# A change to a kernel

A Trainium2 kernel in raw Bass. Each change is traced through the code before it is run; then its result is given, and at the end why.

## The inputs

From the reference program:

~~~python
D_MODEL = 1024
BATCH = 1
SEQ = 512
DEPTH = 2
DEC_BATCH = 8
DEC_SEQ = 16
PAST_LEN = 1024
CHUNK = 64
N_MIXERS = 2
N_GLA_LAYERS = (DEPTH + 1) // 2
N_GDN_LAYERS = DEPTH // 2
DEEPNORM_ALPHA = (2.0 * DEPTH) ** 0.25
DEEPNORM_BETA = (8.0 * DEPTH) ** -0.25
LN_EPS = 1e-5
RMS_EPS = 1e-6
L2_EPS = 1e-6
FFN_RES = 0.5
GLA_HEADS = 4
GLA_DK = D_MODEL // 2 // GLA_HEADS
GLA_DV = D_MODEL // GLA_HEADS
GLA_GATE_RANK = 16
GLA_GATE_TAU = 16.0
GLA_QK_W = GLA_HEADS * GLA_DK
GLA_V_W = GLA_HEADS * GLA_DV
GLA_IN = 2 * GLA_QK_W + 2 * GLA_V_W
GDN_HEAD_DIM = 128
GDN_QK_HEADS = D_MODEL // GDN_HEAD_DIM
GDN_V_HEADS = 2 * GDN_QK_HEADS
GDN_KEY_W = GDN_QK_HEADS * GDN_HEAD_DIM
GDN_VAL_W = GDN_V_HEADS * GDN_HEAD_DIM
GDN_CONV = 4
GDN_CONV_DIM = 2 * GDN_KEY_W + GDN_VAL_W
GDN_IN = GDN_CONV_DIM + GDN_VAL_W + 2 * GDN_V_HEADS
D_FF = ((8 * D_MODEL // 3 + 127) // 128) * 128
kernel_name = 'hybrid_gla_gdn_macaron_stream_step'
~~~

The reference program's inputs, by name, type and shape:

~~~text
x_prompt: float32 [1, 512, 1024]
x_sample: float32 [8, 16, 1024]
state_gla: float32 [8, 1, 4, 128, 256]
state_gdn: float32 [8, 1, 16, 128, 128]
state_gdn_conv: float32 [8, 1, 3, 4096]
ln_g: float32 [2, 3, 1024]
ln_b: float32 [2, 3, 1024]
ffn1_w_gu: float32 [2, 1024, 5632]
ffn1_w_d: float32 [2, 2816, 1024]
ffn2_w_gu: float32 [2, 1024, 5632]
ffn2_w_d: float32 [2, 2816, 1024]
gla_w_in: float32 [1, 1024, 3072]
gla_w_a1: float32 [1, 1024, 16]
gla_w_a2: float32 [1, 16, 512]
gla_b_a: float32 [1, 512]
gla_norm_g: float32 [1, 256]
gla_w_o: float32 [1, 1024, 1024]
gdn_w_in: float32 [1, 1024, 6176]
gdn_conv_w: float32 [1, 4, 4096]
gdn_a_log: float32 [1, 16]
gdn_dt_bias: float32 [1, 16]
gdn_norm_g: float32 [1, 128]
gdn_w_o: float32 [1, 2048, 1024]
~~~

## The kernel

This version passes the check below. Parts that the changes do not touch are left out, as marked.

~~~python
from contextlib import ExitStack
import numpy as np
import concourse.bass as bass
from concourse import mybir
F32 = mybir.dt.float32
F32R = mybir.dt.float32r
U32 = mybir.dt.uint32
ALU = mybir.AluOpType
ACT = mybir.ActivationFunctionType
P = 128
D = 1024
KT = D // P
SEQ = 512
STREAMS, SLEN = 8, 16
TOK = SEQ + STREAMS * SLEN
TT = TOK // P
HALF = TOK // 2
# ... lines 18 to 39 left out
PLAN = [("ffn", 0), ("gla", 0), ("ffn", 1), ("ffn", 2), ("gdn", 0), ("ffn", 3)]
CH_FFN = 2 * FT + len(GROUPS) * KT
CH_GLA = GLA_HEADS * 6 + KT
CH_GDN = 2 * (GDN_KH // 2 * 6 + KT)
N_CHUNKS = sum({"ffn": CH_FFN, "gla": CH_GLA, "gdn": CH_GDN}[kind] for kind, _ in PLAN)
# ... lines 45 to 62 left out
    for at, n in ((C_L128, P), (C_L64, GLA_CHUNK), (C_L16, SLEN)):
# ... lines 64 to 80 left out
def build(nc, wstream, x_in, consts, ln_cols, w_a1, w_a2, b_a, norm_cols, w_ab, a_dt, conv_w, hist_in,
          gla_s, gdn_s, y_out, gla_p_out, gdn_p_out, hist_out, gla_s_out, gdn_s_out):
    with ExitStack() as ctx:
        def sb(name, shape, dt=F32):
            return ctx.enter_context(nc.sbuf_tensor(name, shape, dt))
        x = sb("x", [P, KT, TOK])
        xh = sb("xh", [P, KT, TOK], F32R)
        xl = sb("xl", [P, KT, TOK], F32R)
        hh = sb("hh", [P, 8, TOK], F32R)
        hl = sb("hl", [P, 8, TOK], F32R)
        raw = sb("raw", [P, 2, D])
# ... lines 92 to 103 left out
        work = sb("work", [P, 16384])
        gem = ctx.enter_context(nc.psum_tensor("gem", [P, 2, 2, 512], F32))
        msc = ctx.enter_context(nc.psum_tensor("msc", [P, 4, 512], F32))
        def view(at, *shape):
            n = int(np.prod(shape))
            v = work[:, at:at + n]
            if len(shape) == 1:
                return v
            names = "abcd"[:len(shape)]
            return v.rearrange(f"p ({' '.join(names)}) -> p {' '.join(names)}",
                               **{k: s for k, s in zip(names[1:], shape[1:])})
        def const(at, n=P):
            return cs[:, at:at + n]
        ident, ones = const(C_ID), const(C_ONES)
        ident_r, neg_r = cr[:, 0, :], (cr[:, 1, :], cr[:, 2, :])
        neg_in = view(16 * TOK, 2 * P)
        def over_tiles(m, n):
            return m.unsqueeze(1).broadcast_to([P, n, P])
        class Signal:
            def __init__(self, name, per=1, by=1, before=0):
                self.sem = ctx.enter_context(nc.semaphore(name))
                self.per, self.by = per, by
                self.before = before
            def at(self, step, j=0):
                return (number(step) * self.per + (j + 1 + self.before)) * self.by
        class Tile:
            def __init__(self, b, per, i, j):
                self.n = i * per + (b + j)
                self.half = i * (per // 2) + (b + j) // 2
        def tile(b, per, i, j):
            return b + per * i + j if isinstance(i, int) else Tile(b, per, i, j)
        def number(T):
            return T.n if isinstance(T, Tile) else T
        def half(T):
            return T // 2 if isinstance(T, int) else T.half
        loaded = [Signal("chunk_loaded_even", by=16), Signal("chunk_loaded_odd", by=16)]
        hi_ready = Signal("chunk_hi_ready")
        lo_ready = Signal("chunk_lo_ready")
# ... lines 142 to 160 stand in the diff
        N_IN = 4
        def tail_start(ph):
            n = PLAN.index(ph) + 1
            return (base[PLAN[n]] if n < len(PLAN) else N_CHUNKS) - KT
        def by_k(ap):
            return ap.rearrange("p (k n) -> p k n", k=KT)
        spare = {}
        for ph in PLAN:
            for e in range(2):
                cols = slice(HALF + e * P, HALF + (e + 1) * P)
                for c in (tail_start(ph) + 2 + e, tail_start(ph) + 6 + e):
                    spare[c] = (xh[:, :, cols], xl[:, :, cols])
                if ph != PLAN[0]:
                    top = slice(8 * TOK - (2 - e) * D, 8 * TOK - (1 - e) * D)
                    spare[base[ph] + 2 + e] = tuple(by_k(v[:].rearrange("p k n -> p (k n)")[:, top]) for v in (hh, hl))
        def hi_slot(c):
            return spare[c][0] if c in spare else by_k(wh[:, c % 2, :])
        def lo_slot(c):
            return spare[c][1] if c in spare else by_k(wl[:, c % 2, :])
        def pe_tile(pe, T, par, kts, rh, rl, before=None, k0=0):
            if T >= 2:
                pe.wait_ge(evacuated[par].sem, evacuated[par].at(half(T) - 1))
            pe.wait_ge(lo_ready.sem, lo_ready.at(T))
            for k in range(k0, kts):
                if before:
                    before(k)
                w_hi, w_lo = hi_slot(T)[:, k, :], lo_slot(T)[:, k, :]
                for n, (w, r) in enumerate(((w_hi, rh), (w_hi, rl), (w_lo, rh))):
                    for s in range(2):
                        mm = pe.matmul(gem[:, par, s, 0:HALF], w, r[:, k, s * HALF:(s + 1) * HALF],
                                       start=(k == 0 and n == 0), stop=(k == kts - 1 and n == 2))
            mm.then_inc(tile_done.sem, tile_done.by)
        def slot(par):
            return gem[:, par, :, 0:HALF]
        def halves(ap):
            return ap.rearrange("p (s n) -> p s n", s=2)
        def cast_chunk(act, c, after):
            act.wait_ge(loaded[c % 2].sem, loaded[c % 2].at(c // 2))
            act.wait_ge(tile_done.sem, tile_done.at(after))
            act.copy(hi_slot(c), by_k(raw[:, c % 2, :])).then_inc(hi_ready.sem, hi_ready.by)
        front_of = {base[ph] + j: j for ph in PLAN[1:] for j in range(4)}
        def act_split(act, T, par):
            if isinstance(T, int) and T in front_of:
                if front_of[T] < 2:
                    cast_chunk(act, T + 4, T)
                return
            nxt = half(T) + 1
            act.wait_ge(loaded[par].sem, loaded[par].at(nxt))
            if not (isinstance(T, int) and T < 0):
                act.wait_ge(tile_done.sem, tile_done.at(T))
            act.copy(wh[:, par, :], raw[:, par, :]).then_inc(hi_ready.sem, hi_ready.by)
        def loop(eng, n, body, peel=0):
            for i in range(peel):
                body(i)
            with eng.Fori(peel, n) as i:
                body(i)
# ... lines 217 to 228 stand in the diff
                    T = tile(first, 2, i, par)
                    pool.wait_ge(hi_ready.sem, hi_ready.at(T))
                    pool.tensor_tensor(wl[:, par, :], raw[:, par, :], wh[:, par, :].bitcast(F32),
                                              ALU.subtract)\
                       .then_inc(lo_ready.sem, lo_ready.by)
            loop(pool, (end - first) // 2, body)
        gate = view(0, TOK)
        hid = view(TOK, TOK)
        hid_hi = Signal("hidden_hi_ready")
        hid_lo = Signal("hidden_lo_ready")
        def ffn_parts(occ):
            b, f0 = base["ffn", occ], 0
            for g, n in enumerate(GROUPS):
                yield g, n, occ * FT + f0, b, b + 2 * n
                b += 2 * n + KT
                f0 += n
        def pe_ffn(pe, occ):
            for g, n, f0, b_up, b_down in ffn_parts(occ):
                def up(i):
                    if g == 0 and i == 0:
                        return pe_first_pair(pe, "ffn", occ)
                    for par in range(2):
                        pe_tile(pe, tile(b_up, 2, i, par), par, KT, xh, xl)
                in_line(n, up)
                def need(k):
                    if k == 0:
                        pe.wait_ge(hid_lo.sem, hid_lo.at(f0 + n - 2))
                    if k == n - 1:
                        pe.wait_ge(hid_lo.sem, hid_lo.at(f0 + n - 1))
                def down(i):
                    for par in range(2):
                        pe_tile(pe, tile(b_down, 2, i, par), par, n, hh, hl, before=need)
                if g < len(GROUPS) - 1:
                    in_line(KT // 2, down)
                else:
                    pe_tail(pe, ("ffn", occ), n, need)
        def act_ffn(act, occ):
            for g, n, f0, b_up, b_down in ffn_parts(occ):
                def up(i):
                    T = tile(b_up, 2, i, 0)
                    act.wait_ge(tile_done.sem, tile_done.at(T))
                    act_split(act, T, 0)
# ... lines 271 to 273 left out
                    act_split(act, tile(b_up, 2, i, 1), 1)
                loop(act, n, up, peel=0 if g else 2 if occ else 1)
                def down(i):
                    for par in range(2):
                        act_split(act, tile(b_down, 2, i, par), par)
# ... lines 279 to 282 left out
        def dve_ffn(dve, occ):
            for g, n, f0, b_up, b_down in ffn_parts(occ):
                def up(i):
                    T = tile(b_up, 2, i, 1)
                    dve.wait_ge(evacuated[0].sem, evacuated[0].at(half(T)))
                    dve.wait_ge(tile_done.sem, tile_done.at(T))
# ... lines 289 to 303 left out
        spread = view(5 * TOK, 2, HALF)
        centre = [view(10 * TOK, KT, HALF), view(6 * TOK, KT, HALF)]
        squares_ps = msc[:, 2:4, 0:HALF]
        LN_K = ((0, 1), (1, 2), (2, 4), (4, 6), (6, 8))
        LN_G = [g for g, (a, e) in enumerate(LN_K) for _ in range(a, e)]
        tail_half = Signal("tail_first_half_done", per=4)
        tail_evac = Signal("tail_first_half_evacuated", per=4)
        sum_ready = Signal("z_sum_ready", per=10)
        sqs_ready = Signal("z_square_sum_ready", per=10)
        sq_ready = Signal("z_square_ready", per=12)
        mean_mm = Signal("ln_mean_multiplied", per=2)
        stat_mm = Signal("ln_square_multiplied", per=2)
        mean_sq = Signal("ln_mean_squared", per=2)
        var_ready = Signal("ln_variance_ready", per=2)
        eps_ready = Signal("ln_variance_guarded", per=2)
        std_ready = Signal("ln_std_ready", per=2)
        rstd_ready = Signal("ln_rstd_ready", per=2)
        centred = Signal("ln_tiles_centred", per=2 * len(LN_K))
        normed = Signal("ln_tiles_normed", per=2 * len(LN_K))
        xh_ready = Signal("x_hi_ready", per=2 * KT)
        xl_ready = Signal("x_lo_ready", per=2 * KT)
        x_ready = [Signal("x_first_half_ready", per=KT), Signal("x_second_half_ready", per=KT)]
        def in_half(s):
            return slice(s * HALF, (s + 1) * HALF)
        def mean_bank(s):
            return msc[:, 2 * s, 0:HALF]
        def rstd_bank(s):
            return msc[:, 2 * s + 1, 0:HALF]
        def dve_down(dve, b_down, scale):
            def body(i):
                for par in range(2):
                    T = tile(b_down, 2, i, par)
                    xt = x[:, i * 2 + par, :]
                    dve.wait_ge(tile_done.sem, tile_done.at(T))
# ... lines 338 to 340 left out
        def pe_tail(pe, ph, kts, need):
            L, T0 = LN_OF[ph], tail_start(ph)
            early = ph[0] != "ffn"
            if early:
                pe_tile_parts(pe, T0 + 1, 1, range(EARLY), rh=hh, rl=hl)
            for m in range(4):
                pe_tile(pe, T0 + m, m % 2, kts, hh, hl, before=need, k0=EARLY if early and m < 2 else 0)
            for s in range(2):
                for j in range(4):
                    T = T0 + 4 + j
                    if s == 0:
                        pe.wait_ge(evacuated[j % 2].sem, evacuated[j % 2].at(half(T0 + 2 + j % 2)))
                        pe.wait_ge(lo_ready.sem, lo_ready.at(T))
                    else:
                        pe.wait_ge(tail_evac.sem, tail_evac.at(L, j))
                    for k in range(kts):
                        if s == 1 and j == 0 and k == 4:
                            pe_ln_sums(pe, ph, 0)
                        w_hi, w_lo = hi_slot(T)[:, k, :], lo_slot(T)[:, k, :]
                        for n, (w, r) in enumerate(((w_hi, hh), (w_hi, hl), (w_lo, hh))):
                            mm = pe.matmul(gem[:, j % 2, j // 2, 0:HALF], w, r[:, k, in_half(s)],
# ... lines 362 to 364 left out
                    else:
                        mm.then_inc(tile_done.sem, tile_done.by)
# ... lines 367 to 383 left out
        def act_tail(act, ph):
# ... lines 385 to 395 left out
            def square(s, j):
# ... lines 397 to 400 left out
                if j < 3:
                    act.wait_ge(sqs_ready.sem, sqs_ready.at(L, 3 + 3 * s + j))
                    out = msc[:, 2 + s, 0:HALF]
# ... lines 404 to 413 left out
            def hi(s, k):
# ... lines 415 to 417 left out
                act.activation(xh[:, k, in_half(s)], centre[s][:, k, :], ACT.Identity, scale=lnc[:, L, 0, k:k + 1],
# ... lines 419 to 464 left out
        def dve_tail(dve, ph, scale):
            L, T0 = LN_OF[ph], tail_start(ph)
            more = ph != PLAN[-1]
            for m in range(4):
                par, xt = m % 2, x[:, m, :]
                dve.wait_ge(tile_done.sem, tile_done.at(T0 + m))
# ... lines 471 to 484 left out
            def take(s, j):
# ... lines 486 to 488 left out
                else:
                    dve.wait_ge(tile_done.sem, tile_done.at(T0 + 4 + j))
                ins = dve.scalar_tensor_tensor(out=xt, in0=xt, scalar=scale, in1=gem[:, j % 2, j // 2, 0:HALF],
# ... lines 492 to 504 left out
            def add_square(s, j):
                dve.wait_ge(sq_ready.sem, sq_ready.at(L, 4 + 4 * s + j))
                dve.wait_ge(sqs_ready.sem, sqs_ready.at(L, 3 + 3 * s + j))
                dve.tensor_tensor(zsqs[:, in_half(s)], zsqs[:, in_half(s)], msc[:, 2 + s, 0:HALF], ALU.add)\
                   .then_inc(sqs_ready.sem, sqs_ready.by)
            def less_mean(s, g):
                a, e = LN_K[g]
                dve.wait_ge(mean_sq.sem, mean_sq.at(L, s))
                dve.scalar_tensor_tensor(out=centre[s][:, a:e, :],
                                         in0=mean_bank(s).unsqueeze(1).broadcast_to([P, e - a, HALF]), scalar=-1.0 / D,
# ... lines 515 to 528 left out
            def by_rstd(s, g):
# ... lines 530 to 532 left out
                dve.tensor_tensor(centre[s][:, a:e, :], centre[s][:, a:e, :],
                                  rstd_bank(s).unsqueeze(1).broadcast_to([P, e - a, HALF]), ALU.mult)\
# ... lines 535 to 566 left out
            less_mean(0, 4)
            by_rstd(0, 4)
            less_mean(1, 0)
            less_mean(1, 1)
            variance(1)
            less_mean(1, 2)
            inverse_root(1)
            by_rstd(1, 0)
            by_rstd(1, 1)
            full(0)
            full(1)
            by_rstd(1, 2)
            full(2)
            full(3)
            less_mean(1, 3)
            by_rstd(1, 3)
            full(4)
            full(5)
            less_mean(1, 4)
            by_rstd(1, 4)
            full(6)
            full(7)
        def pool_chunk(pool, c):
            pool.wait_ge(hi_ready.sem, hi_ready.at(c))
            pool.tensor_tensor(lo_slot(c), by_k(raw[:, c % 2, :]), hi_slot(c).bitcast(F32), ALU.subtract)\
                .then_inc(lo_ready.sem, lo_ready.by)
        def pool_ln(pool, ph, c):
            L = LN_OF[ph]
            def lo(s, ks):
                for k in ks:
                    pool.wait_ge(xh_ready.sem, xh_ready.at(L, s * KT + k))
                    pool.wait_ge(x_ready[s].sem, x_ready[s].at(L, k))
                    pool.tensor_tensor(xl[:, k, in_half(s)], x[:, k, in_half(s)], xh[:, k, in_half(s)].bitcast(F32),
                                       ALU.subtract).then_inc(xl_ready.sem, xl_ready.by)
            pool_chunk(pool, c)
            pool_chunk(pool, c + 1)
            lo(0, range(KT))
            pool_chunk(pool, c + 2)
# ... lines 605 to 611 stand in the diff
            return ap.rearrange("p (t n) -> p t n", t=TT)
        def col(t, n=P):
            return slice(t * n, (t + 1) * n)
        def bc(ap, n):
            return ap.unsqueeze(2).broadcast_to([P, ap.shape[1], n])
        def transposes(pe, out, src, signal):
            for t in range(TT):
                mm = pe.transpose(out[:, col(t)], src[:, col(t)], ident)
            mm.then_inc(signal.sem, signal.by)
        def pe_tile_parts(pe, T, par, parts, need=None, rh=xh, rl=xl):
            if parts[0] == 0:
                if T >= 2:
                    pe.wait_ge(evacuated[par].sem, evacuated[par].at(half(T) - 1))
                pe.wait_ge(lo_ready.sem, lo_ready.at(T))
            for k in parts:
                w_hi, w_lo = hi_slot(T)[:, k, :], lo_slot(T)[:, k, :]
                for n, (w, r) in enumerate(((w_hi, rh), (w_lo, rh), (w_hi, rl))):
                    if need and n != 1:
                        need(k, n // 2)
                    for s in range(2):
                        mm = pe.matmul(gem[:, par, s, 0:HALF], w, r[:, k, s * HALF:(s + 1) * HALF],
                                       start=(k == 0 and n == 0), stop=(k == KT - 1 and n == 2))
            if parts[-1] == KT - 1:
                mm.then_inc(tile_done.sem, tile_done.by)
        EARLY = KT - 2
        def early_products(pe, b_down, ready, last_step, a, e):
            if a == 0 < e:
                pe.wait_ge(ready.sem, ready.at(last_step - 1, 1))
            for n in range(a, e):
                m, k = n // EARLY, n % EARLY
                pe_tile_parts(pe, b_down + m, m, [k], rh=hh, rl=hl)
        def by_column_groups(pe, w):
            for s in range(2):
                for r in range(2):
                    for j in range(NROW):
                        mm = pe.matmul(msc[ROWS * j:ROWS * (j + 1), s, 0:HALF], w[:, NROW * r + j, :],
                                       x[:, NROW * r + j, s * HALF:(s + 1) * HALF], start=r == 0, stop=r == 1,
                                       skip_group_check=True)
            return mm
        def pe_first_pair(pe, kind, occ):
# ... lines 652 to 663 stand in the diff
                for n, w in enumerate((hi_slot(b + par), lo_slot(b + par))):
                    pe.matmul(gem[:, par, s, 0:HALF], w[:, k, :], xh[:, k, s * HALF:(s + 1) * HALF],
                              start=k == 0 and n == 0, stop=False)
            def lo_product(par, s, k):
                return pe.matmul(gem[:, par, s, 0:HALF], hi_slot(b + par)[:, k, :], xl[:, k, s * HALF:(s + 1) * HALF],
                                 start=False, stop=k == KT - 1)
            for s in range(2):
                for par in range(2):
                    pe.wait_ge(evacuated[par].sem, evacuated[par].at(half(b + par) - 2 + s))
                    pe.wait_ge(lo_ready.sem, lo_ready.at(b + par))
                both = KT if s == 0 else KT // 2
                for k in range(both):
                    pe.wait_ge(xh_ready.sem, xh_ready.at(L, s * KT + k))
                    hi_products(0, s, k)
                    hi_products(1, s, k)
                    if s == 0 and k == 2:
                        pe_ln_sums(pe, prev, 1)
                    if k >= 2:
                        pe.wait_ge(xl_ready.sem, xl_ready.at(L, s * KT + k - 2))
                        lo_product(0, s, k - 2)
                        lo_product(1, s, k - 2)
                for par in range(2):
                    for k in range(both, KT):
                        pe.wait_ge(xh_ready.sem, xh_ready.at(L, s * KT + k))
                        hi_products(par, s, k)
                    for k in range(both - 2, KT):
                        pe.wait_ge(xl_ready.sem, xl_ready.at(L, s * KT + k))
                        mm = lo_product(par, s, k)
                    if s == 1:
                        mm.then_inc(tile_done.sem, tile_done.by)
        def pe_projection(pe, b_down, ready, last_step, ph=None):
            def need(k):
                if k == 0:
                    pe.wait_ge(ready.sem, ready.at(last_step - 1, 1))
                if k == KT - 2:
                    pe.wait_ge(ready.sem, ready.at(last_step, 1))
            def down(i):
                for par in range(2):
                    pe_tile(pe, tile(b_down, 2, i, par), par, KT, hh, hl, before=need)
            if ph:
                pe_tail(pe, ph, KT, need)
            else:
                in_line(KT // 2, down)
        def act_projection(act, b_down):
            def down(i):
                for par in range(2):
                    act_split(act, tile(b_down, 2, i, par), par)
# ... lines 711 to 732 left out
        gla = {n: Signal("gla_" + n, per=p) for n, p in dict(
            rank_mm=1, rank=1, logit_mm=TT, logit_act=3 * TT, la=TT, zeroed=1,
# ... lines 735 to 737 left out
        a_pad = Signal("gla_params_padded")
        a_param = Signal("gla_params_loaded", by=16)
        a_sld = Signal("gla_state_loaded", by=16)
        a_sst = Signal("gla_state_stored", per=2, by=16)
# ... lines 742 to 746 left out
        def pe_gla(pe, occ):
            b = base["gla", 0]
            L = LN_OF["ffn", 0]
            def first(j):
                pe_tile_parts(pe, b + j, j % 2, range(KT))
# ... lines 752 to 758 left out
            for t in range(TT):
# ... lines 760 to 764 left out
                if t:
                    pe_tile_parts(pe, b + 2, 0, range(2 * t - 2, 2 * t))
            first(3)
            def body(i, last=False):
                h = i
                def parts(a, b):
                    if last:
# ... lines 772 to 774 left out
                    for n in range(a, min(b, 2 * KT) if last else b):
                        pe_tile_parts(pe, gla_tile(i, GLA_ORDER[n // KT]), n // KT % 2, [n % KT])
# ... lines 777 to 798 left out
                for n in range(NCK):
                    t, c = n // 2, n % 2
                    rows = slice(GLA_CHUNK * c, GLA_CHUNK * (c + 1))
# ... lines 802 to 826 left out
                for r in range(2):
                    for j in range(NROW):
                        two = slice(ROWS * j, ROWS * (j + 1))
# ... lines 830 to 836 left out
                for j in range(NROW):
                    two = slice(ROWS * j, ROWS * (j + 1))
# ... lines 839 to 842 left out
                pe.wait_ge(gla["on"].sem, gla["on"].at(h))
# ... lines 844 to 849 left out
            body(GLA_HEADS - 1, last=True)
# ... lines 851 to 853 left out
        def gla_loop(eng, body):
            with eng.Fori(0, GLA_HEADS - 1) as i:
                body(i)
            body(GLA_HEADS - 1, last=True)
        def act_gla(act, occ):
            b = base["gla", 0]
            def copy_in(T, par, j):
                act.wait_ge(tile_done.sem, tile_done.at(T))
                act.copy(halves(a_in[j]), slot(par)).then_inc(evacuated[par].sem, evacuated[par].by)
                act_split(act, T, par)
            copy_in(b, 0, 0)
            act.wait_ge(gla["rank_mm"].sem, gla["rank_mm"].at(0))
            act.copy(halves(a_rank), msc[:, 0:2, 0:HALF])\
# ... lines 867 to 880 left out
            def body(i, last=False):
                h = i
                def tile_out(n):
                    j, par = GLA_ORDER[n], n % 2
                    if last and j < 4:
                        return
                    T = gla_tile(i, j)
                    act.wait_ge(tile_done.sem, tile_done.at(T))
                    if j >= 4:
                        act.activation(halves(a_z[j - 4]), slot(par), ACT.Silu).then_inc(evacuated[par].sem, evacuated[par].by)
                    else:
                        act.copy(halves(a_in[j]), slot(par)).then_inc(evacuated[par].sem, evacuated[par].by)
                    act_split(act, T, par)
                act.dma_start(a_sin.rearrange("p s d n -> p s (d n)"), gla_s[h]).then_inc(a_sld.sem, a_sld.by)
                act.wait_ge(gla["v_mm"].sem, gla["v_mm"].at(h, 0))
                act.copy(a_vt[:, :, 0:P], tiles5(pair[1])).then_inc(gla["v"].sem, gla["v"].by)
                act.wait_ge(gla["v_mm"].sem, gla["v_mm"].at(h, 1))
                act.copy(a_vt[:, :, P:2 * P], tiles5(pair[0])).then_inc(gla["v"].sem, gla["v"].by)
# ... lines 899 to 905 left out
                act.copy(a_ket, tiles5(pair[0])).then_inc(gla["ke"].sem, gla["ke"].by)
                tile_out(1)
                root_table(act)
                for n in range(NCK):
                    if n % 2:
                        act.wait_ge(gla["o_mm"].sem, gla["o_mm"].at(h, n))
                        act.copy(a_o[:, n // 2, :], msc[:, (n // 2) % 2, 0:2 * P]).then_inc(gla["o"].sem, gla["o"].by)
# ... lines 913 to 916 left out
                act.copy(a_o[:, PT, :], msc[:, 0, 0:2 * P]).then_inc(gla["o"].sem, gla["o"].by)
# ... lines 918 to 932 left out
        def dve_gla(dve, occ):
            b = base["gla", 0]
            dve.wait_ge(x_ready[0].sem, x_ready[0].at(LN_OF["ffn", 0], KT - 1))
            dve.memset(a_att, 0.0).then_inc(gla["zeroed"].sem, gla["zeroed"].by)
# ... lines 937 to 941 left out
            def body(i, last=False):
# ... lines 943 to 965 left out
                dve.wait_ge(gla["zeroed"].sem, gla["zeroed"].at(0))
# ... lines 967 to 1007 left out
                dve.tensor_tensor(a_o, a_o, bc(a_std, 2 * P), ALU.mult).then_inc(gla["on"].sem, gla["on"].by)
# ... lines 1009 to 1020 left out
        def split_hidden(dve, src, slot_pair, d, step, S):
            to = slot_pair * 2 + d
            k = step * 2 + (d + (0 if S is gla else 2 * GLA_HEADS))
# ... lines 1024 to 1035 left out
        def gate_of(v, last):
            return d_in[v] if last else d_z[v]
# ... lines 1038 to 1086 left out
        gdn = {n: Signal("gdn_" + n, per=p) for n, p in dict(
# ... lines 1088 to 1094 left out
        d_sst = Signal("gdn_state_stored", per=2, by=16, before=1)
        gdn["og"].before = 2
        conv_step = Signal("conv_step", per=4)
# ... lines 1098 to 1106 left out
        QUADS = [slice(ROWS * q, ROWS * (q + 1)) for q in range(NROW)]
        def gdn_start(s_half):
            return base["gdn", 0] + 4 + s_half * (4 * 6 + KT)
        def gdn_tile(hf, i, n, last):
            return tile(gdn_start(hf), 6, i, n - 4 if last else n)
        def unit(v, t):
            return TT * v + t
        def units(v, n=TT):
            return slice(TT * v, TT * v + n)
# ... lines 1116 to 1119 left out
        def bank5(v, j, q=slice(0, P)):
            return msc[q, 2 * v + j, 0:TT * ROWS].rearrange("p (t n) -> p t n", t=TT)
        def bank4(v, j, q, at=0, n=ROWS):
            return msc[q, 2 * v + j, at:at + PT * n].rearrange("p (t n) -> p t n", t=PT)
        def pe_gdn(pe, occ):
            b = base["gdn", 0]
            L = LN_OF[PLAN[PLAN.index(("gdn", 0)) - 1]]
            def first(j):
                pe_tile_parts(pe, b + j, j % 2, range(KT))
# ... lines 1129 to 1135 left out
            pe_tile_parts(pe, b + 2, 0, range(0, 2))
# ... lines 1137 to 1140 left out
            pe_tile_parts(pe, b + 2, 0, range(2, KT))
            first(3)
# ... lines 1143 to 1154 left out
            def body(hf, i, last=False):
                s = i + 4 * hf
                def parts(a, b):
                    if not last:
                        for n in range(a, b):
                            pe_tile_parts(pe, gdn_tile(hf, i, n // KT, last), n // KT % 2, [n % KT])
                        return
                    a, b = GDN_LAST[a], GDN_LAST[b]
                    for n in range(a, min(b, 2 * KT)):
                        pe_tile_parts(pe, gdn_tile(hf, i, 4 + n // KT, last), n // KT, [n % KT])
# ... lines 1165 to 1238 left out
                lower, upper = slice(0, 2 * ROWS), slice(2 * ROWS, P)
# ... lines 1240 to 1262 left out
                ks, qs, tw, o = (msc[:, j, 0:2 * P] for j in range(4))
                for t in range(PT):
# ... lines 1265 to 1272 left out
                    pe.matmul(ks, d_kq[:, 0, col(t)], both, start=True, stop=True)
                    pe.matmul(qs, d_kq[:, 1, col(t)], both, start=True, stop=True)\
                      .then_inc(gdn["ks_mm"].sem, gdn["ks_mm"].by)
                    if t == 1:
# ... lines 1277 to 1279 left out
                        for a in range(2):
                            for r in range(2):
                                for j in range(NROW):
                                    two = slice(ROWS * j, ROWS * (j + 1))
# ... lines 1284 to 1302 left out
                    for v in range(2):
                        mm = pe.matmul(ks[:, col(v)], d_ke[:, v, :], d_vn[:, v, :], start=True, stop=True)
# ... lines 1305 to 1321 left out
                for v in range(2):
                    for j in range(NROW):
                        two = slice(ROWS * j, ROWS * (j + 1))
# ... lines 1325 to 1328 left out
                pe.wait_ge(gdn["on"].sem, gdn["on"].at(s))
# ... lines 1330 to 1339 left out
        def gdn_in_line(hf, body):
            for i in range(GDN_KH // 2):
                body(hf, i, last=hf == 1 and i == GDN_KH // 2 - 1)
        def act_gdn(act, occ):
            b = base["gdn", 0]
            def conv_in(T, par, tilenum, first):
                act.wait_ge(tile_done.sem, tile_done.at(T))
                if not first:
                    act.wait_ge(conv_done.sem, conv_done.at(tilenum - 1))
                act.copy(d_xp[:, HIST:HIST + HALF], gem[:, par, 0, 0:HALF])
                act.copy(d_xp[:, HIST + HALF:XS0], gem[:, par, 1, 0:SEQ - HALF])
                act.copy(d_xp[:, XS0:XPW].rearrange("p (s n) -> p s n", s=STREAMS)[:, :, HIST:],
                                gem[:, par, 1, SEQ - HALF:HALF].rearrange("p (s n) -> p s n", s=STREAMS))\
                   .then_inc(evacuated[par].sem, evacuated[par].by)
                act_split(act, T, par)
# ... lines 1355 to 1384 left out
            def body(hf, i, last=False):
                s = i + 4 * hf
                def conv_end(j):
                    if not last:
                        freed = (gdn["qk_mm"], s, j) if j < 2 else (gdn["v_mm"], s, j - 2)
                        conv_out(j, s * 4 + (4 + j), freed)
                def tile_out(j, split_done=False):
                    T = gdn_tile(hf, i, j, last)
                    if j < 4:
                        if not last:
                            conv_in(T, j % 2, s * 4 + (4 + j), False)
                        return
                    act.wait_ge(tile_done.sem, tile_done.at(T))
                    if not last:
                        act.wait_ge(gdn["att"].sem, gdn["att"].at(s, 1))
                    act.activation(halves(gate_of(j - 4, last)), slot(j % 2), ACT.Silu)\
                       .then_inc(evacuated[j % 2].sem, evacuated[j % 2].by)
                    if not split_done:
                        act_split(act, T, j % 2)
# ... lines 1404 to 1417 left out
                for j in range(2):
                    act.wait_ge(gdn["v_mm"].sem, gdn["v_mm"].at(s, j))
                    act.copy(d_vt[:, j], tiles5(pair[j])).then_inc(gdn["v"].sem, gdn["v"].by)
                for j in range(2):
                    act.wait_ge(gdn["kq_mm"].sem, gdn["kq_mm"].at(s, j))
                    act.copy(d_kq[:, 1 - j, :], pair[j]).then_inc(gdn["kq"].sem, gdn["kq"].by)
                act.wait_ge(gdn["qkm_mm"].sem, gdn["qkm_mm"].at(s))
                act.copy(d_qk, pair[1]).then_inc(gdn["qkm"].sem, gdn["qkm"].by)
# ... lines 1426 to 1431 left out
                tile_out(4 if last else 1)
# ... lines 1433 to 1435 left out
                for v in range(2):
                    act.wait_ge(gdn["t"].sem, gdn["t"].at(s, after(SMALL - 1, v)))
                    for q in QUADS[0:2]:
                        act.copy(t64[q, v, :, q], c_T[q, v, 0:PT, :])
                    for q in QUADS:
                        ins = act.copy(d_U[q, units(v), q], c_U[q, v, :, :])
# ... lines 1442 to 1482 left out
                if not last:
                    act_split(act, gdn_tile(hf, i, 4, last), 0)
# ... lines 1485 to 1496 left out
        def dve_gdn(dve, occ):
            b = base["gdn", 0]
            def conv(T, par, tilenum, head, j, first=False, taps=range(CONV)):
                if 0 in taps and not first:
# ... lines 1501 to 1531 left out
            conv(b, 0, 0, 0, 0, first=True)
            dve.wait_ge(gdn["ab_part"].sem, gdn["ab_part"].at(0))
            dve.tensor_copy(halves(d_ab), msc[:, 0:2, 0:HALF]).then_inc(gdn["ab"].sem, gdn["ab"].by)
# ... lines 1535 to 1566 left out
            def body(hf, i, last=False):
                s = i + 4 * hf
                def convolve(j, taps=range(CONV)):
                    if not last:
                        conv(gdn_tile(hf, i, j, last), j % 2, s * 4 + (4 + j), s + 1, j, taps=taps)
# ... lines 1572 to 1592 left out
                def small_mask(lv, q=slice(0, P)):
# ... lines 1594 to 1617 left out
                def cut(lv, v):
# ... lines 1619 to 1621 left out
                    elif lv == SMALL:
                        ins = dve.tensor_copy(c_P5[:, v], bank4(v, 0, slice(0, P)))
                    else:
                        q = slice(2 * ROWS, P)
# ... lines 1626 to 1629 left out
                def merge(lv, v):
# ... lines 1631 to 1638 left out
                    else:
                        q = slice(0, 2 * ROWS)
# ... lines 1641 to 1698 left out
                def gate_outputs(v):
                    dve.wait_ge(gdn["og_mm"].sem, gdn["og_mm"].at(s, v))
                    dve.wait_ge(evacuated[v].sem, evacuated[v].at(half(gdn_tile(hf, i, 4 + v, last))))
                    dve.scalar_tensor_tensor(out=d_og[v], in0=pair[v], scalar=nrm[:, 2:3], in1=gate_of(v, last),
# ... lines 1703 to 1716 left out
                        dve.wait_ge(gdn["s_zero"].sem, gdn["s_zero"].at(s))
                    else:
                        dve.wait_ge(gdn["state"].sem, gdn["state"].at(s, t - 1))
                    for v in range(2):
                        ins = dve.scalar_tensor_tensor(out=d_s[:, v, :], in0=d_s[:, v, :],
                                                       scalar=num("egl", t, v), in1=msc[:, 0, col(v)],
                                                       op0=ALU.mult, op1=ALU.add)
                    ins.then_inc(gdn["state"].sem, gdn["state"].by)
                    outputs(t)
                key_ends(PT)
                decay_stream(1)
                dve.wait_ge(gdn["vn"].sem, gdn["vn"].at(s, PT))
                spread_values()
                outputs(PT)
                dve.wait_ge(gdn["osq"].sem, gdn["osq"].at(s, NU - 1))
                dve.tensor_scalar(d_os, d_os, 1.0 / P, RMS_EPS, ALU.mult, ALU.add).then_inc(gdn["oss"].sem, gdn["oss"].by)
                dve.wait_ge(gdn["ostd"].sem, gdn["ostd"].at(s))
                dve.reciprocal(d_ors, d_ors).then_inc(gdn["ors"].sem, gdn["ors"].by)
                dve.wait_ge(gdn["ors"].sem, gdn["ors"].at(s))
                flat_o = d_o.rearrange("p t v n -> p (t v) n")
                dve.tensor_tensor(flat_o, flat_o, bc(d_ors, P), ALU.mult).then_inc(gdn["on"].sem, gdn["on"].by)
                new_stream(0)
                new_stream(1)
                for v in range(2):
                    gate_outputs(v)
                for v in range(2):
                    split_hidden(dve, d_og[v], i, v, s, gdn)
            for hf in range(2):
                gdn_in_line(hf, body)
                if hf == 0:
                    dve_down(dve, proj_start(hf), ALPHA)
                else:
                    dve_tail(dve, ("gdn", 0), 1.0)
        PE_OF = {"ffn": pe_ffn, "gla": pe_gla, "gdn": pe_gdn}
        ACT_OF = {"ffn": act_ffn, "gla": act_gla, "gdn": act_gdn}
        DVE_OF = {"ffn": dve_ffn, "gla": dve_gla, "gdn": dve_gdn}
        y_stored = Signal("y_stored", per=2 * KT, by=16)
        block = ctx.enter_context(nc.Block())
# ... lines 1755 to 1760 stand in the diff
                sp.dma_start(dst, src).then_inc(a_param.sem, a_param.by)
# ... lines 1762 to 1768 stand in the diff
                    sp.wait_ge(x_ready[s].sem, x_ready[s].at(LN_OF[PLAN[-1]], k))
                    sp.dma_start(y_out[:, k, cols], x[:, k, cols]).then_inc(y_stored.sem, y_stored.by)
            sp.wait_ge(conv_done.sem, conv_done.at(4 * GDN_KH - 1))
            sp.dma_start(hist_out, newh[:]).then_inc(hist_stored.sem, hist_stored.by)
            sp.wait_ge(y_stored.sem, y_stored.at(0, 2 * KT - 1))
            sp.wait_ge(hist_stored.sem, hist_stored.at(0))
            sp.wait_ge(d_sst.sem, d_sst.at(GDN_KH - 1, 1))
        @block.gpsimd
        def _(pool):
            done = 0
            for ph in PLAN:
                T0 = tail_start(ph)
                pool_supply(pool, done, T0 + 2)
                for c in range(T0 + 2, T0 + KT):
                    pool_chunk(pool, c)
                if ph != PLAN[-1]:
                    pool_ln(pool, ph, T0 + KT)
                    done = T0 + KT + 4
# ... lines 1787 to 1804 stand in the diff
               .then_inc(rounded.sem, rounded.by)
            for kind, occ in PLAN:
                DVE_OF[kind](dve, occ)
        @block.tensor
        def _(pe):
            for kind, occ in PLAN:
                PE_OF[kind](pe, occ)
            pe_ln_sums(pe, PLAN[-1], 1)
def chunk(w):
    k = w.shape[0] // P
    out = np.zeros((P, KT, P), w.dtype)
    out[:, :k] = w.reshape(k, P, P).transpose(1, 0, 2)
    return out.reshape(P, D)
def lay_weights(ins):
    out = np.zeros((N_CHUNKS, P, D), np.float32)
    n = 0
    def put(w, row, col, rows=D):
        nonlocal n
        out[n] = chunk(w[row:row + rows, col:col + P])
        n += 1
    def put_head(w, first, gates):
        for c in first:
            put(w, 0, c)
        for c in gates:
            put(w, 0, c)
    for kind, occ in PLAN:
        if kind == "ffn":
            name, layer = f"ffn{occ % 2 + 1}", occ // 2
            gu, dn, f0 = ins[name + "_w_gu"][layer], ins[name + "_w_d"][layer], 0
            for g in GROUPS:
                for f in range(f0, f0 + g):
                    put(gu, 0, f * P)
                    put(gu, 0, D_FF + f * P)
                for m in range(KT):
                    put(dn, f0 * P, m * P, g * P)
                f0 += g
        elif kind == "gla":
            w, wo = ins["gla_w_in"][0], ins["gla_w_o"][0]
            qkv = [(h * P, 512 + h * P, 1024 + 2 * h * P, 1024 + (2 * h + 1) * P) for h in range(GLA_HEADS)]
# ... lines 1844 to 1857 left out
    assert n == N_CHUNKS
# ... lines 1859 to 1861 left out
def kernel(**ins):
# ... lines 1863 to 1873 left out
    arrays = {
        "wstream": lay_weights(ins),
        "x_in": columns(tokens, KT).transpose(0, 2, 1),
# ... lines 1877 to 1909 left out
~~~

## The check

Each version is built for the chip and then run in the instruction-level simulator with its race detector on. The run must end, and the outputs must be finite and agree with the reference within bounds. A version can fail by a data race, a semaphore race, a deadlock, NaN or inf, wrong values, a read of memory that it has not written, or a refusal by the build. The simulator fills memory that was never written with NaN and refuses most reads of bytes that still belong to an earlier tile.

## Change 1, to the kernel above

~~~diff
--- before.py
+++ after.py
@@ -142,19 +142,25 @@
         tile_done = Signal("tile_done")
         evacuated = [Signal("even_tile_evacuated"), Signal("odd_tile_evacuated")]
         inputs_loaded = Signal("inputs_loaded", by=16)
-        start_split = Signal("start_split")
+        start_hi = [Signal("start_hi_even"), Signal("start_hi_odd")]
+        start_lo = Signal("start_lo")
+        zeroed = Signal("start_zeroed")
         rounded = Signal("masks_rounded")
         base, first_tile = {}, 0
         for kind, occ in PLAN:
             base[kind, occ] = first_tile
             first_tile += {"ffn": CH_FFN, "gla": CH_GLA, "gdn": CH_GDN}[kind]
         LN_OF = {("ffn", 0): 0, ("gla", 0): 1, ("ffn", 1): 2, ("ffn", 2): 3, ("gdn", 0): 4, ("ffn", 3): 5}
-        x_loaded = [Signal("x_first_half_loaded", by=16), Signal("x_second_half_loaded", by=16)]
+        X_PIECES = ((0, 1), (1, 2), (2, 4), (4, 6), (6, 8))
+        x_loaded = [Signal(f"x_piece{n}_loaded", by=16) for n in range(len(X_PIECES))]
+        def x_piece(k):
+            return next(x_loaded[n] for n, (a, b) in enumerate(X_PIECES) if a <= k < b)
         def load_start(sp):
-            for h in range(2):
-                sp.dma_start(raw[:, h, :], wstream[h]).then_inc(loaded[h].sem, loaded[h].by)
-                ks = slice(h * KT // 2, (h + 1) * KT // 2)
-                sp.dma_start(x[:, ks, :], x_in[:, ks, :]).then_inc(x_loaded[h].sem, x_loaded[h].by)
+            sp.dma_start(raw[:, 0, :], wstream[0]).then_inc(loaded[0].sem, loaded[0].by)
+            for n, (a, b) in enumerate(X_PIECES):
+                sp.dma_start(x[:, a:b, :], x_in[:, a:b, :]).then_inc(x_loaded[n].sem, x_loaded[n].by)
+                if n == 1:
+                    sp.dma_start(raw[:, 1, :], wstream[1]).then_inc(loaded[1].sem, loaded[1].by)
             for dst, src in ((cs[:], consts[:, 0:N_CONST]), (neg_in, consts[:, N_CONST:N_LOADED]), (lnc[:], ln_cols),
                              (nrm[:], norm_cols)):
                 sp.dma_start(dst, src).then_inc(inputs_loaded.sem, inputs_loaded.by)
@@ -217,12 +223,14 @@
         def in_line(n, body):
             for i in range(n):
                 body(i)
-        def sp_supply(sp):
-            with sp.Fori(1, N_CHUNKS // 2) as i:
-                for par in range(2):
-                    T = tile(0, 2, i, par)
-                    sp.wait_ge(lo_ready.sem, lo_ready.at(T) - 2)
-                    sp.dma_start(raw[:, par, :], wstream[number(T)]).then_inc(loaded[par].sem, loaded[par].by)
+        def sp_chunk_pair(sp, i):
+            for par in range(2):
+                T = tile(0, 2, i, par)
+                sp.wait_ge(lo_ready.sem, lo_ready.at(T) - 2)
+                sp.dma_start(raw[:, par, :], wstream[number(T)]).then_inc(loaded[par].sem, loaded[par].by)
+        def sp_supply(sp, first):
+            with sp.Fori(first, N_CHUNKS // 2) as i:
+                sp_chunk_pair(sp, i)
         def pool_supply(pool, first, end):
             def body(i):
                 for par in range(2):
@@ -605,7 +613,6 @@
             lo(1, range(KT // 2))
             pool_chunk(pool, c + 3)
             lo(1, range(KT // 2, KT))
-        start_split.per = 2
         flat = msc[:].rearrange("p b n -> p (b n)")
         pair = [flat[:, 0:TOK], flat[:, 2 * 512:2 * 512 + TOK]]
         def tiles5(ap):
@@ -652,12 +659,30 @@
             ph, b = (kind, occ), base[kind, occ]
             if ph != PLAN[0]:
                 return pe_front(pe, PLAN[PLAN.index(ph) - 1], b)
-            def need(k, part):
-                pe.wait_ge(start_split.sem, start_split.at(k, part))
-            pe_tile_parts(pe, b, 0, range(KT // 2), need)
-            pe_tile_parts(pe, b + 1, 1, range(KT // 2))
-            pe_tile_parts(pe, b, 0, range(KT // 2, KT), need)
-            pe_tile_parts(pe, b + 1, 1, range(KT // 2, KT))
+            def products(T, w, r, k, last=False):
+                for s in range(2):
+                    mm = pe.matmul(gem[:, T, s, 0:HALF], w[:, k, :], r[:, k, s * HALF:(s + 1) * HALF],
+                                   start=k == 0 and w is hi_of[T] and r is xh, stop=last)
+                return mm
+            hi_of, lo_of = (hi_slot(0), hi_slot(1)), (lo_slot(0), lo_slot(1))
+            pe.wait_ge(zeroed.sem, zeroed.at(0))
+            for _ in range(4):
+                pe.matmul(msc[:, 0, :], view(0, P), view(P, 512), start=True, stop=True)
+            for ks in (range(KT // 2), range(KT // 2, KT)):
+                for T in range(2):
+                    pe.wait_ge(hi_ready.sem, hi_ready.at(T))
+                    for k in range(ks[0], ks[-1] + 2):
+                        if k in ks:
+                            pe.wait_ge(start_hi[k % 2].sem, start_hi[k % 2].at(k // 2))
+                            products(T, hi_of[T], xh, k)
+                        if k > ks[0]:
+                            pe.wait_ge(start_lo.sem, start_lo.at(k - 1))
+                            products(T, hi_of[T], xl, k - 1)
+                    pe.wait_ge(lo_ready.sem, lo_ready.at(T))
+                    for k in ks:
+                        mm = products(T, lo_of[T], xh, k, k == KT - 1)
+                    if ks[-1] == KT - 1:
+                        mm.then_inc(tile_done.sem, tile_done.by)
         def pe_front(pe, prev, b):
             L = LN_OF[prev]
             def hi_products(par, s, k):
@@ -1755,6 +1780,7 @@
         @block.sync
         def _(sp):
             load_start(sp)
+            sp_chunk_pair(sp, 1)
             sp.wait_ge(a_pad.sem, a_pad.at(0))
             copies = [(a_w2[ROWS * j:ROWS * j + RANK, :], w_a2) for j in range(NROW)]
             for dst, src in ((a_w1[:, :, 0:RANK], w_a1), *copies, (a_b[0:1, :], b_a)):
@@ -1762,7 +1788,7 @@
             for dst, src in ((d_wab, w_ab), (d_adt, a_dt.broadcast_to([P, 2, GDN_VH])),
                              (convw[:], conv_w), (hist[:], hist_in)):
                 sp.dma_start(dst, src).then_inc(d_param.sem, d_param.by)
-            sp_supply(sp)
+            sp_supply(sp, 2)
             for s in range(2):
                 cols = slice(s * HALF, (s + 1) * HALF)
                 for k in range(KT):
@@ -1787,18 +1813,24 @@
         @block.scalar
         def _(act):
             act_split(act, -2, 0)
-            act_split(act, -1, 1)
+            for k in range(1, KT, 2):
+                act.wait_ge(x_piece(k).sem, x_piece(k).at(0))
+                act.copy(xh[:, k, :], x[:, k, :]).then_inc(start_hi[1].sem, start_hi[1].by)
+                if k == 1:
+                    act_split(act, -1, 1)
             for kind, occ in PLAN:
                 ACT_OF[kind](act, occ)
         @block.vector
         def _(dve):
+            dve.memset(view(0, P + 512), 0.0).then_inc(zeroed.sem, zeroed.by)
             dve.memset(view(18 * TOK, KT * ROWS + 512), 0.0).then_inc(a_pad.sem, a_pad.by)
             for k in range(KT):
-                dve.wait_ge(x_loaded[2 * k // KT].sem, x_loaded[2 * k // KT].at(0))
-                dve.tensor_copy(xh[:, k, :], x[:, k, :]).then_inc(start_split.sem, start_split.by)
-                dve.wait_ge(start_split.sem, start_split.at(k))
+                if k % 2 == 0:
+                    dve.wait_ge(x_piece(k).sem, x_piece(k).at(0))
+                    dve.tensor_copy(xh[:, k, :], x[:, k, :]).then_inc(start_hi[0].sem, start_hi[0].by)
+                dve.wait_ge(start_hi[k % 2].sem, start_hi[k % 2].at(k // 2))
                 dve.tensor_tensor(xl[:, k, :], x[:, k, :], xh[:, k, :].bitcast(F32), ALU.subtract)\
-                   .then_inc(start_split.sem, start_split.by)
+                   .then_inc(start_lo.sem, start_lo.by)
             dve.wait_ge(inputs_loaded.sem, 16 * N_IN)
             dve.tensor_copy(cr[:, 0, :], ident)
             dve.tensor_copy(cr[:, 1:3, :], neg_in.rearrange("p (a n) -> p a n", a=2))\
~~~

### Trace

**Step 1. The hunks, in order.**
- Signals: `start_split` gives way to `start_hi[0..1]`, `start_lo` and `zeroed`. `x_loaded` grows from 2 semaphores to 5, one per range of `X_PIECES`. `load_start` issues raw[0], x piece 0, x piece 1, raw[1], then x pieces 2, 3, 4.
- SP: the loop body becomes `sp_chunk_pair`, and `sp_supply` takes `first`.
- `start_split.per = 2` is removed.
- `pe_first_pair`: four warm-up matmuls write msc bank 0 from `work[0:640]`, then the product order for tiles 0 and 1 is rewritten over the four gem banks.
- SP block: `sp_chunk_pair(sp, 1)` runs before the `a_pad` wait, and the supply loop starts at 2.
- ACT block: ACT copies `xh` for odd k, with chunk 1's split after k=1. DVE block: a memset of `work[0:640]`, `xh` for even k, `xl` for all k.

**Step 2. Do the x pieces cover the waits?**
The ranges (0,1),(1,2),(2,4),(4,6),(6,8) cover k = 0..7 once. ACT waits for k=1 on piece 1, k=3 on piece 2, k=5 on piece 3 and k=7 on piece 4. DVE waits for k=0,2,4,6 on pieces 0,2,3,4. Each `at(0)` is (0+0+1)*16 = 16, and each semaphore has one DMA, so 16 means landed, as the Trainium skill's page on DMA requires of a completion count. DVE has no direct wait for piece 1 before reading x[:,1]. It waits `start_hi[1]` ≥ 1, and ACT makes that increment only after its own wait on piece 1. The chain orders the read.

**Step 3. The xh to xl handoff.**
At k=0 DVE increments `start_hi[0]` to 1 and waits `at(0)`=1. At k=1 it waits `start_hi[1]` ≥ 1, from ACT's k=1 copy. At k=4 it waits `start_hi[0]` ≥ 3, its third even copy. At k=7 it waits `start_hi[1]` ≥ 4, ACT's fourth. DVE alone increments `start_hi[0]` and `start_lo`; ACT alone increments `start_hi[1]`. No wait can be met by a foreign increment. The read-after-write within DVE has its semaphore wait, which the Trainium skill's Vector engine page asks for. An F32R destination for `act.copy` is the form already used for `wh`.

**Step 4. ACT's queue and chunks 0 and 1.**
`act_split(act, -2, 0)`: half(-2) = -1, nxt = 0, wait `loaded[0]` ≥ 16, `hi_ready` becomes 1. After the k=1 copy, `act_split(act, -1, 1)`: half = -1, nxt = 0, `loaded[1]` ≥ 16, `hi_ready` becomes 2. Pool waits 1 and 2 and brings `lo_ready` to 1 and 2. Neither ACT step waits on PE, and DVE's k=1 wait needs only raw[0] and x piece 1, both issued up front. No cycle appears.

**Step 5. PE's products.**
First half, T=0: `hi_ready` ≥ 1. The loop runs k = 0..4. k=0 gives hi·xh with start. k=1 waits `start_hi[1]` ≥ 1, gives hi·xh, then waits `start_lo` ≥ 1 for hi·xl of 0. k=4 is outside ks, so it gives only hi·xl of 3 after `start_lo` ≥ 4. Then `lo_ready` ≥ 1 and lo·xh for 0..3. T=1 repeats with `hi_ready` ≥ 2 and `lo_ready` ≥ 2. Second half: k = 4..8; k=4 gives no xl product since 4 > 4 is false, and k=8 gives xl of 7 after `start_lo` ≥ 8. Every k has all three products once.

Does `start` fire exactly once per bank? `w is hi_of[T]` compares the same tuple element that is passed, and `r is xh` is false for xl. It holds only at k=0, for s=0 and s=1, and is the bank's first product. `stop` holds only for lo·xh at k=7, on both s. By the Trainium skill's PSUM page a first matmul clears its whole bank; the four tile/half pairs each have a 512-column fp32 bank, so interleaving T=0 with T=1 clears nothing live.

**Step 6. Slot reuse after the pair.**
`tile_done` reaches 1 after T=0's last product and 2 after T=1's. ACT overwrites wh[0] only after `tile_done` ≥ 1, and Pool overwrites wl[0] after the following `hi_ready`. T=0's products in both halves precede that increment, and matmuls complete in order. Could T=1 still need slot 0? It uses `hi_slot(1)`; 0 and 1 are not in `spare`, whose entries start at tail or later-phase numbers. Closed.

**Step 7. Warm-up matmuls.**
`zeroed` ≥ 1 follows the memset of work columns 0..639. The operands are 0..127 and 128..639, exactly those. The output is 128 partitions × 512 fp32 = 2048 bytes, one bank; both operands are fp32 in SBUF. `neg_in` starts at 10240 and the pad memset at 11520, so neither meets columns 0..639.

`gate = view(0, TOK)` shares those bytes. Its ACT write in `up` comes after `act.wait_ge(tile_done.sem, tile_done.at(T))`, and `tile_done` 1 follows the warm-ups in PE order and hence the memset. The write line is left out, but the wait stands before its place. The printed later groups such as `start=r == 0` clear the bits; the zeros are never consumed as a seed in the printed lines.

**Step 8. SP order.**
`sp_chunk_pair(sp, 1)`: T = 2, 3 are ints. The waits are `lo_ready` ≥ 3-2 = 1 and ≥ 2. Those values mean Pool has finished with raw[0] and raw[1], and ACT finished before Pool started. The loads bring `loaded` to 32, which `act_split(act, 0, 0)` wants: nxt = 1, `at(1)` = 32. Could the wait now placed before the parameter loads block? Pool's `lo_ready` 1 and 2 need only steps 2 to 4, not `a_param` or `d_param`. The loop from 2 begins with chunks 4 and 5; none is skipped or loaded twice.

**Step 9. Later writers of x, xh, xl.**
ACT now reads x at odd k. `dve_down` writes x after a `tile_done` wait; PE had waited `start_hi[1]` ≥ 4 before `tile_done` 1, so ACT's reads precede. DVE's xl writes and xh reads precede `start_lo` ≥ 8, also before `tile_done` 1. The tail rewrites of xh and xl come after tiles of the phase.

**Step 10. Names and resources.**
Six more semaphores are allocated. The total cannot be formed, since the `gla` and `gdn` dictionaries are partly left out. No printed line outside the diff uses `start_split` or `x_loaded`. No SBUF is added.

**Step 11. Weighing.**
No fault was found. The riskiest new access is the warm-up read of `work[0:640]` beside `gate`; it is closed by `pe.wait_ge(zeroed.sem, zeroed.at(0))` on one side and ACT's `tile_done` wait on the other. What remains is the semaphore total and unseen lines. The forecast is a pass.

Verdict before the run: it passes the check (chance of passing: 90 in 100).

### Result

The version passed the check. It also gave the right result on a Trainium2 chip.

## Why change 1 passed

A near version failed with a data race:

~~~text
RaceCondition: Single-core race (core 0)
WRITE(work) without proper synchronization with prior op READ(work) which is PE instruction #4, but this WRITE is only synchronized with PE instructions through #0. The current op is SDMA packets on HWDGE queue of SP (qSPDynamicHW) engines 0,1,2,3,4,5,6,7,8,9,10,11,12,13,14,15 (#13 on engine 0).
Prior Instruction I-7699 :  PE Matmult out=[dt.float32@msc_set:[[2048, 128], [1, 512]]] in=[dt.float32@work_set+11648:[[16384, 128], [1, 512]], dt.float32@work_set+11520:[[16384, 128], [1, 128]]] start_tensor_calc=True stop_tensor_calc=True tile_size=(128, 128) tile_position=(0, 0) 
[cut]
~~~

From that version to this one:

~~~diff
--- before.py
+++ after.py
@@ -145,4 +145,5 @@
         start_hi = [Signal("start_hi_even"), Signal("start_hi_odd")]
         start_lo = Signal("start_lo")
+        zeroed = Signal("start_zeroed")
         rounded = Signal("masks_rounded")
         base, first_tile = {}, 0
@@ -665,8 +666,7 @@
                 return mm
             hi_of, lo_of = (hi_slot(0), hi_slot(1)), (lo_slot(0), lo_slot(1))
-            pe.wait_ge(a_pad.sem, a_pad.at(0))
-            idle = view(18 * TOK, P), view(18 * TOK + P, 512)
+            pe.wait_ge(zeroed.sem, zeroed.at(0))
             for _ in range(4):
-                pe.matmul(msc[:, 0, :], *idle, start=True, stop=True)
+                pe.matmul(msc[:, 0, :], view(0, P), view(P, 512), start=True, stop=True)
             for ks in (range(KT // 2), range(KT // 2, KT)):
                 for T in range(2):
@@ -1823,4 +1823,5 @@
         @block.vector
         def _(dve):
+            dve.memset(view(0, P + 512), 0.0).then_inc(zeroed.sem, zeroed.by)
             dve.memset(view(18 * TOK, KT * ROWS + 512), 0.0).then_inc(a_pad.sem, a_pad.by)
             for k in range(KT):
~~~

The place most exposed is the warm-up's read of `work`, because the SP queue fills part of `work` very early. Before its parameter loads SP waits only for `lo_ready` 1 and 2 (in `sp_chunk_pair(sp, 1)`) and for `a_pad`. None of these depends on PE.

The near version read `view(18 * TOK, P)` and `view(18 * TOK + P, 512)`, which start at 11520 and 11648, the two offsets in the message. Its PE wait on `a_pad` ordered those reads after the memset but not before the next writer. The message says so: the SP DMA is synchronized with PE only through #0, while the reader is PE instruction #4. The DMA is likely the load of `a_w1`, whose exact place is not printed.

The passing version reads `view(0, P)` and `view(P, 512)`, columns 0 to 639, zeroed by their own memset under `zeroed`. That range is `gate = view(0, TOK)`. In `act_ffn` the wait `act.wait_ge(tile_done.sem, tile_done.at(T))` stands before the left-out lines that likely write it. `tile_done` 1 comes from a later matmul on the PE queue, and the Trainium skill's TensorE page has matmuls complete in program order.

The deciding rule comes from the message: a write needs a synchronization path from the earlier read. The code shows which path exists.

The trace in hindsight. Step 7 decided it: it tied the warm-up's reads to `zeroed` before them and to ACT's `tile_done` wait after them. The recount agrees: columns 0 to 639, `neg_in` at 10240, the pad at 11520, and six more semaphores (nine new against three old).

Step 7 compared the range with the pad's memset but did not check SP's parameter DMAs, the writers that caught the near version; the destinations of `a_w1`, `d_wab` and the rest are left out. It also rested on left-out lines for the `gate` write and for the later users of msc bank 0. Step 10 left the semaphore total open. The pass settles these doubts for the simulator and build, and the right chip result agrees.

To carry over. When dummy matmuls that read scratch memory are added, check the next writer of those bytes as well as the one that initialized them. A DMA that waits on the same memset semaphore as the reader is not ordered after the read.
